# A change to a kernel

A Trainium2 kernel in Tile. Each change is traced through the code before it is run; then its result is given, and at the end why.

## The inputs

From the reference program:

~~~python
D_MODEL = 1024
BATCH = 1
SEQ = 512
DEPTH = 2
CHUNK = 64
Q_BLOCK = 128
D_MIX = D_MODEL
SSD_WIDTH = D_MIX // 2
SSD_HEAD_DIM = 64
SSD_HEADS = SSD_WIDTH // SSD_HEAD_DIM
SSD_GROUPS = 2
SSD_HPG = SSD_HEADS // SSD_GROUPS
SSD_STATE = 128
SSD_CONV = 4
SSD_CONV_DIM = SSD_WIDTH + 2 * SSD_GROUPS * SSD_STATE
SSD_IN = SSD_WIDTH + SSD_CONV_DIM + SSD_HEADS
FOX_WIDTH = D_MIX // 4
FOX_HEAD_DIM = 64
FOX_HEADS = FOX_WIDTH // FOX_HEAD_DIM
FOX_IN = 3 * FOX_WIDTH + FOX_HEADS
SCONV_WIDTH = D_MIX - SSD_WIDTH - FOX_WIDTH
SCONV_K = 3
SCONV_IN = 3 * SCONV_WIDTH
D_IN_PROJ = SSD_IN + FOX_IN + SCONV_IN
D_FF = 2816
ALPHA = (2 * DEPTH) ** 0.25
BETA = (8 * DEPTH) ** -0.25
LN_EPS = 1e-5
RMS_EPS = 1e-5
N_SUB = 3
kernel_name = "hybrid_ssd_fox_shortconv_macaron_deepnorm_adaln"
_first_inputs = setup_inputs
_narrow_inputs = setup_inputs
~~~

The reference program's inputs, by name, type and shape:

~~~text
x: float32 [1, 512, 1024]
c: float32 [1, 1024]
ln_in_g: float32 [1024]
ln_in_b: float32 [1024]
ada_w: float32 [2, 1024, 9216]
ada_b: float32 [2, 9216]
ffn1_w_in: float32 [2, 1024, 5632]
ffn1_w_out: float32 [2, 2816, 1024]
mix_w_in: float32 [2, 1024, 3084]
mix_w_out: float32 [2, 1024, 1024]
ssd_conv_w: float32 [2, 4, 1024]
ssd_conv_b: float32 [2, 1024]
ssd_dt_bias: float32 [2, 8]
ssd_a_log: float32 [2, 8]
ssd_d: float32 [2, 8]
ssd_norm_g: float32 [2, 512]
fox_f_bias: float32 [2, 4]
sconv_w: float32 [2, 3, 256]
ffn2_w_in: float32 [2, 1024, 5632]
ffn2_w_out: float32 [2, 2816, 1024]
ln_g: float32 [2, 3, 1024]
ln_b: float32 [2, 3, 1024]
~~~

## The kernel

This version passes the check below. Parts that the changes do not touch are left out, as marked.

~~~python
from contextlib import ExitStack
import concourse.bass as bass
import concourse.tile as tile
from concourse import mybir
from concourse._compat import with_exitstack
from concourse.masks import make_identity
F32 = mybir.dt.float32
F32R = mybir.dt.float32r
BF16 = mybir.dt.bfloat16
AF = mybir.ActivationFunctionType
ALU = mybir.AluOpType
AX = mybir.AxisListType
P = 128
D = 1024
T = 512
NT = T // P
KD = D // P
DFF = 2816
NPAIR = DFF // 256
DEPTH = 2
ALPHA = (2 * DEPTH) ** 0.25
LN_EPS = 1e-5
RMS_EPS = 1e-5
NEG = -1.0e30
NLONG = 26
NTMP = 7
NW = 7
LAG = 3
WSZ = 1072
C_Z, C_XS, C_B, C_C, C_DT = 0, 512, 1024, 1280, 1536
C_Q, C_K, C_V, C_F = 1544, 1800, 2056, 2312
C_SB, C_SC, C_SX = 2316, 2572, 2828
class InOrder:
    def __init__(self, tc, eng):
        self.tc, self.eng, self.prev, self.on = tc, eng, None, False
    def __getattr__(self, name):
        f = getattr(self.eng, name)
        def call(*a, **k):
            ins = f(*a, **k)
            if self.on:
                if self.prev is not None:
                    issue_after(self.tc, ins, self.prev)
                self.prev = ins
            return ins
        return call
def issue_after(tc, ins, prev):
    tc.add_manual_dep(ins.ins, prev.ins.name,
                      mybir.DependencyInfo(mybir.DependencyClass.NoSync, mybir.DependencyReason.DATA),
                      reason="issue order")
@with_exitstack
def trunk(ctx, tc, x, c, ln_in_g, ln_in_b, ada_w, ada_b, ffn1_w_in, ffn1_w_out,
# ... lines 52 to 54 left out
    nc = tc.nc
    pool, sp = nc.gpsimd, nc.sync
    pe, dve, act = (InOrder(tc, e) for e in (nc.tensor, nc.vector, nc.scalar))
    const = ctx.enter_context(tc.tile_pool(name="const", bufs=1))
    rawp = ctx.enter_context(tc.tile_pool(name="rawp", bufs=2))
    adap = ctx.enter_context(tc.tile_pool(name="adap", bufs=2))
    whp = ctx.enter_context(tc.tile_pool(name="whp", bufs=NW))
    wlp = ctx.enter_context(tc.tile_pool(name="wlp", bufs=NW))
    lp = ctx.enter_context(tc.tile_pool(name="lp", bufs=NLONG))
    tp = ctx.enter_context(tc.tile_pool(name="tp", bufs=NTMP))
    hp = ctx.enter_context(tc.tile_pool(name="hp", bufs=1))
    sm = ctx.enter_context(tc.tile_pool(name="sm", bufs=3))
    psa = ctx.enter_context(tc.tile_pool(name="psa", bufs=4, space=bass.MemoryType.PSUM))
    psb = ctx.enter_context(tc.tile_pool(name="psb", bufs=4, space=bass.MemoryType.PSUM))
    def pa(shape, name):
        return psa.tile(shape, F32, tag="a", name=name)
    def pb(shape, name):
        return psb.tile(shape, F32, tag="b", name=name)
    def slot(shape, dt, name):
        return lp.tile(shape, dt, tag="s", name=name)
    def tmp(shape, name, dt=F32):
        return tp.tile(shape, dt, tag="t", name=name)
    def mm3(ps, lh, ll, rh, rl, first, last):
        pe.matmul(ps, ll, rh, start=first, stop=False)
        pe.matmul(ps, lh, rl, start=False, stop=False)
        pe.matmul(ps, lh, rh, start=False, stop=last)
    def after(ins, prev):
        if prev is not None:
            issue_after(tc, ins, prev)
    ident = const.tile([P, P], F32, name="ident")
    make_identity(nc, ident)
    ones = const.tile([P, P], F32, name="ones")
    pool.memset(ones, 1.0)
    mhalf = const.tile([P, 2], F32, name="mhalf")
    pool.memset(mhalf, -0.5)
    cT = const.tile([P, KD], F32, name="cT")
    xt = [const.tile([P, D], F32, name=f"x{t}") for t in range(NT)]
    def load_x(t):
        sp.dma_start(xt[t], x[0, t * P:(t + 1) * P, :])
    R_CW, R_CB, R_SW, NROW = 72, 104, 112, 118
    vT = [const.tile([P, NROW], F32, name=f"vT{l}") for l in range(DEPTH)]
    lnT = const.tile([P, 96], F32, name="lnT")
    firstT = const.tile([P, 32], F32, name="firstT")
    def rows_v(l):
        rows = slot([NROW, P], F32, f"rows{l}")
        act.dma_start(rows[0:72, :], ada_b[l].rearrange("(r p) -> r p", p=P))
        act.dma_start(rows[R_CW:R_CB, :], ssd_conv_w[l].rearrange("k (c p) -> (k c) p", p=P))
        act.dma_start(rows[R_CB:R_SW, :], ssd_conv_b[l].rearrange("(c p) -> c p", p=P))
        act.dma_start(rows[R_SW:NROW, :], sconv_w[l].rearrange("k (c p) -> (k c) p", p=P))
        return rows
    def rows_ln():
        rows = slot([96, P], F32, "rowsl")
        act.dma_start(rows[0:48, :], ln_g.rearrange("l j (r p) -> (l j r) p", p=P))
        act.dma_start(rows[48:96, :], ln_b.rearrange("l j (r p) -> (l j r) p", p=P))
        return rows
    def rows_first():
        rows = slot([32, P], F32, "rowsf")
        sp.dma_start(rows[0:16, :], ada_b[0, 0:2 * D].rearrange("(r p) -> r p", p=P))
        sp.dma_start(rows[16:24, :], ln_in_g.rearrange("(r p) -> r p", p=P))
        sp.dma_start(rows[24:32, :], ln_in_b.rearrange("(r p) -> r p", p=P))
        return rows
    def columns(dst, rows):
        n = rows.shape[0]
        ps = pb([P, n], f"pv_{dst.tensor.name}")
        pe.transpose(ps, rows, ident[0:n, 0:n])
        dve.tensor_copy(dst, ps)
    identb = const.tile([P, P], BF16, name="identb")
    onesr = const.tile([P, P], F32R, name="onesr")
    upper = const.tile([P, P], F32, name="upper")
    slowr = const.tile([P, P], F32R, name="slowr")
    slow = const.tile([P, P], F32, name="slow")
    selr = const.tile([100, 4, P], F32R, name="selr")
    negmb = const.tile([P, P], BF16, name="negmb")
    sgn12 = const.tile([P, 12], F32, name="sgn12")
    def masks():
        dve.tensor_copy(identb, ident)
        dve.tensor_copy(onesr, ones)
        pool.affine_select(upper, ones, pattern=[[1, P]], compare_op=ALU.is_ge, fill=0.0,
                           base=0, channel_multiplier=-1)
        pool.affine_select(slow, ones, pattern=[[-1, P]], compare_op=ALU.is_gt, fill=0.0,
                           base=0, channel_multiplier=1)
        dve.tensor_copy(slowr, slow)
        negm = tmp([P, P], "negm")
        pool.memset(negm, 0.0)
        dve.tensor_copy(selr, negm[0:100, 0:4].unsqueeze(2).to_broadcast([100, 4, P]))
        for o in (0, 32, 64, 96):
            dve.tensor_copy(selr[o:o + 4], ident[o:o + 4, o:o + 4].unsqueeze(2).to_broadcast([4, 4, P]))
        pool.affine_select(negm, negm, pattern=[[-1, P]], compare_op=ALU.is_ge, fill=NEG,
                           base=0, channel_multiplier=1)
        dve.tensor_copy(negmb, negm)
        pool.memset(sgn12[:, 0:4], -1.0)
        pool.memset(sgn12[:, 4:12], 1.0)
    bias12, na12, dbc = [], [], []
    def small_loads(l):
        b = const.tile([P, 12], F32, name=f"bias12{l}")
        sp.dma_start(b[:, 0:4], fox_f_bias[l].partition_broadcast(P))
        sp.dma_start(b[:, 4:12], ssd_dt_bias[l].partition_broadcast(P))
        bias12.append(b)
        na = const.tile([P, 12], F32, name=f"na12{l}")
        sp.dma_start(na[:, 4:12], ssd_a_log[l].partition_broadcast(P))
        pool.memset(na[:, 0:4], -1.0)
        na12.append(na)
        d = const.tile([P, 8], F32, name=f"dbc{l}")
        sp.dma_start(d, ssd_d[l].partition_broadcast(P))
        dbc.append(d)
    gates = {}
    aff = {}
    modA = [None] * 7
    modB = [None] * 7
    ln_done = [None]
    def ada_acc(l, col):
        w = ada_w[l].rearrange("(p k) f -> p k f", k=KD)
        acc = [slot([P, 512], F32, f"acc{l}_{col}_{h}") for h in range(2)]
        for k in range(KD):
            raw = adap.tile([P, D], F32, tag="ra", name=f"ra{l}_{col}_{k}")
            sp.dma_start(raw, w[:, k, col:col + D])
            for h in range(2):
                rk = raw[:, h * 512:(h + 1) * 512]
                if k == 0:
                    after(dve.tensor_scalar(acc[h], rk, cT[:, 0:1], None, op0=ALU.mult), ln_done[0])
                else:
                    dve.scalar_tensor_tensor(acc[h], rk, cT[:, k:k + 1], acc[h],
                                             op0=ALU.mult, op1=ALU.add)
            yield acc
        for _ in range(LAG):
            yield acc
    def new_mod(s):
        modA[s] = const.tile([P, KD], F32, name=f"modA{s}")
        modB[s] = const.tile([P, KD], F32, name=f"modB{s}")
    def mod_finish(s, a, b, psc, pss):
        l, j = divmod(s, 3)
        if s == 0:
            shift, scale, g, be = (firstT[:, r + a:r + b] for r in (0, 8, 16, 24))
        else:
            r = j * 24
            shift, scale = vT[l][:, r + a:r + b], vT[l][:, r + 8 + a:r + 8 + b]
            r = 8 * (s - 1)
            g, be = lnT[:, r + a:r + b], lnT[:, 48 + r + a:48 + r + b]
        sc, sh = modA[s][:, a:b], modB[s][:, a:b]
        mt = sm.tile([P, KD], F32, tag="mtmp", name="mtmp")[:, a:b]
        dve.scalar_tensor_tensor(sc, psc, 1.0, scale, op0=ALU.add, op1=ALU.add)
        dve.tensor_tensor(sh, pss, shift, ALU.add)
        dve.tensor_tensor(mt, sc, be, ALU.mult)
        dve.tensor_tensor(sh, sh, mt, ALU.add)
        dve.tensor_tensor(sc, sc, g, ALU.mult)
    def ada_ss(s):
# ... lines 201 to 203 left out
        for which in (1, 0):
            acc = None
            for acc in ada_acc(l, (j * 3 + which) * D):
                yield
            ps = pb([P, KD], f"pm{s}_{which}")
            for k in range(KD):
                pe.matmul(ps[:, k:k + 1], acc[k // 4][:, (k % 4) * P:(k % 4 + 1) * P], ones[:, 0:1],
                          start=True, stop=True)
            if which == 1:
                sc = sm.tile([P, KD], F32, tag="sc", name="sc", bufs=2)
# ... lines 214 to 217 left out
    FIRST = ((0, 4), (4, 2), (6, 2))
    def ada_first(part):
        w = ada_w[0].rearrange("(p k) f -> p k f", k=KD)
        kk, nk = FIRST[part]
        n = nk * P
        raws = []
        for which, pl, tag in ((1, whp, "wh"), (0, wlp, "wl")):
            c0 = which * D + kk * P
            for k in range(0, KD, 2):
                if part == 0:
                    raw = pl.tile([P, 2, n], F32, tag=tag, name=f"rf{part}_{which}_{k}")
# ... lines 229 to 233 left out
    def sum_first(part, raws):
        n = FIRST[part][1] * P
        acc = [None, None]
        for which in (1, 0):
            r = raws[(1 - which) * KD:(2 - which) * KD]
            a = acc[which] = tmp([P, n], f"af{part}_{which}")
            for k in range(KD):
                if k == 0:
                    dve.tensor_scalar(a, r[0], cT[:, 0:1], None, op0=ALU.mult)
                else:
                    dve.scalar_tensor_tensor(a, r[k], cT[:, k:k + 1], a, op0=ALU.mult, op1=ALU.add)
                yield acc
    def mod_first(part, acc):
        kk, nk = FIRST[part]
        ps = pb([P, 2, nk], f"pmf{part}")
        for which in (1, 0):
            for j in range(nk):
                pe.matmul(ps[:, which, j:j + 1], acc[which][:, j * P:(j + 1) * P], ones[:, 0:1],
                          start=True, stop=True)
        return lambda: mod_finish(0, kk, kk + nk, ps[:, 1], ps[:, 0])
    def ada_gate(s):
        l, j = divmod(s, 3)
        col = (j * 3 + 2) * D
        gate = [slot([P, 512], F32, f"gate{s}_{h}") for h in range(2)]
        for h in range(2):
            sp.dma_start(gate[h], ada_b[l, col + h * 512:col + h * 512 + 512].partition_broadcast(P))
        acc = None
        for acc in ada_acc(l, col):
            yield
        for h in range(2):
            hi, lo = tmp([P, 512], "gh", F32R), tmp([P, 512], "gl", F32R)
            act.activation(hi, acc[h], AF.Copy)
            dve.tensor_tensor(lo, acc[h], hi.bitcast(F32), ALU.subtract)
            yield
            ps = pb([P, 512], f"pg{s}_{h}")
            pe.matmul(ps, onesr, hi, start=True, stop=False)
            pe.matmul(ps, onesr, lo, start=False, stop=True)
            dve.tensor_tensor(gate[h], ps, gate[h], ALU.add)
        gates[s] = gate
    def ln_vectors(s):
        g, b = (ln_in_g, ln_in_b) if s == 0 else (ln_g[(s - 1) // 3, (s - 1) % 3], ln_b[(s - 1) // 3, (s - 1) % 3])
        for n, v in (("g", g), ("b", b)):
            for h in range(2):
                a = slot([P, 512], F32, f"ln{n}{s}_{h}")
                act.dma_start(a, v[h * 512:(h + 1) * 512].partition_broadcast(P))
                aff[s, n, h] = a
    pending = []
    credit = [0.0, 0.0]
    def begin(*gens):
        pending.extend(gens)
        credit[0] = 0.0
        credit[1] = len(pending) and 2.6 if len(gens) > 2 else 1.5
    def tick():
        credit[0] += credit[1]
        while pending and credit[0] >= 1:
            try:
                next(pending[0])
                credit[0] -= 1
            except StopIteration:
                pending.pop(0)
    def drain():
        while pending:
            try:
                next(pending[0])
            except StopIteration:
                pending.pop(0)
    def load(w, c0, r0, k, n, name):
        raw = rawp.tile([P, 2048], F32, tag="raw", name="r" + name)
        v = raw[:, :k * n].rearrange("p (k f) -> p k f", f=n)
        sp.dma_start(v, w[r0:r0 + k * P, c0:c0 + n].rearrange("(k p) f -> p k f", p=P))
        return v
    last = [None]
    def split(v, name):
        a, b = v.shape[1], v.shape[2]
        wh = whp.tile([P, WSZ], F32R, tag="wh", name="h" + name)[:, :a * b].rearrange("p (a b) -> p a b", b=b)
        wl = wlp.tile([P, WSZ], F32R, tag="wl", name="l" + name)[:, :a * b].rearrange("p (a b) -> p a b", b=b)
        after(act.activation(wh, v, AF.Copy), last[0])
        dve.tensor_tensor(wl, v, wh.bitcast(F32), ALU.subtract)
        return wh, wl
    def cols_unit(w, c0, name):
        v = load(w, c0, 0, KD, 256, name)
        return [split(v[:, :, j * P:(j + 1) * P], f"{name}_{j}") for j in range(2)]
    def rows_unit(w, r0, c0, nk, name):
        v = load(w, c0, r0, nk, 512, name)
        return [split(v[:, 2 * j:2 * j + 2, :], f"{name}_{j}") for j in range(nk // 2)]
    hT = [None, None]
    def new_hT(s):
        hT[0] = hp.tile([P, KD, T], F32R, tag="hh", name=f"hh{s}")
        hT[1] = hp.tile([P, KD, T], F32R, tag="hl", name=f"hl{s}")
    def ln_stat(t, h, st):
        dve.bn_stats(st[:, h, :], xt[t][:, h * 512:(h + 1) * 512])
    def new_st(t):
        return sm.tile([P, 2, 6], F32, tag=f"st{t}", name=f"st{t}", bufs=1)
    def ln_mr(st):
        mv = sm.tile([P, 2], F32, tag="mv", name="mv")
        dve.bn_aggr(mv, st)
        ve = sm.tile([P, 1], F32, tag="ve", name="ve")
        dve.tensor_scalar(ve, mv[:, 1:2], LN_EPS, None, op0=ALU.add)
        rs = sm.tile([P, 1], F32, tag="rs", name="rs")
        pool.tensor_tensor(rs, ve, mhalf[:, 0:1], ALU.pow)
        return mv[:, 0:1], rs
    def finish(t, st):
        mu, rs = ln_mr(st)
        for h in range(2):
            hs = slice(h * 512, (h + 1) * 512)
            xh = xt[t][:, hs]
            dve.scalar_tensor_tensor(xh, xh, mu, aff[6, "g", h], op0=ALU.subtract, op1=ALU.mult)
            dve.scalar_tensor_tensor(xh, xh, rs, aff[6, "b", h], op0=ALU.mult, op1=ALU.add)
            sp.dma_start(out[0, t * P:(t + 1) * P, hs], xh)
    def ln_norm(t, st):
        mu, rs = ln_mr(st)
        dve.tensor_scalar(xt[t], xt[t], mu, rs, op0=ALU.subtract, op1=ALU.mult)
    def modulate(s, t, qq=(0, 1)):
        ts = slice(t * P, (t + 1) * P)
        for q in qq:
            qs = slice(q * 4, q * 4 + 4)
            ps = pb([P, 4, P], f"ptr{s}_{t}_{q}")
            for k in range(4):
                kk = q * 4 + k
                pe.transpose(ps[:, k, :], xt[t][:, kk * P:(kk + 1) * P], ident)
            hf = tmp([P, 4, P], f"hf{s}_{t}_{q}")
            for k in range(4):
                kk = q * 4 + k
                act.activation(hf[:, k, :], ps[:, k, :], AF.Identity,
                               scale=modA[s][:, kk:kk + 1], bias=modB[s][:, kk:kk + 1])
            act.activation(hT[0][:, qs, ts], hf, AF.Copy)
            ln_done[0] = dve.tensor_tensor(hT[1][:, qs, ts], hf, hT[0][:, qs, ts].bitcast(F32), ALU.subtract)
    def transpose_first(kk):
        ps = pb([P, T], f"ptr0_{kk}")
        for t in range(NT):
            pe.transpose(ps[:, t * P:(t + 1) * P], xt[t][:, kk * P:(kk + 1) * P], ident)
        return ps
    def modulate_first(kk, ps):
        hf = tmp([P, T], f"hf0_{kk}")
        act.activation(hf, ps, AF.Identity, scale=modA[0][:, kk:kk + 1], bias=modB[0][:, kk:kk + 1])
        act_last[0] = act.activation(hT[0][:, kk, :], hf, AF.Copy)
        yield
        ln_done[0] = dve.tensor_tensor(hT[1][:, kk, :], hf, hT[0][:, kk, :].bitcast(F32), ALU.subtract)
    act_last = [None]
    st0 = [new_st(t) for t in range(NT)]
    def ln_in(t):
        ln_stat(t, 0, st0[t])
        yield
        ln_stat(t, 1, st0[t])
        mu, rs = ln_mr(st0[t])
        yield
        nb = sm.tile([P, 1], F32, tag="nb", name="nb")
        dve.scalar_tensor_tensor(nb, mu, -1.0, rs, op0=ALU.mult, op1=ALU.mult)
        act.activation(xt[t], xt[t], AF.Identity, scale=rs, bias=nb)
        yield
    def start():
# ... lines 385 to 401 left out
        def go(part, n):
            for _ in range(n):
                acc[part] = next(sums[part])
        units, banks, trs = [[], [], []], [], {}
        def lo(which, j):
            units[which].append(split(v[which][:, :, j * P:(j + 1) * P], f"{("i0_0_0", "i0_0_1", "i0_1_0")[which]}_{j}"))
        def mod(kk, *between):
            m = modulate_first(kk, trs[kk])
            next(m)
            for f in between:
                f()
            for _ in m:
                pass
        def products(k, whiches=(0, 1)):
            for which in whiches:
                for j in range(2):
                    wh, wl = units[which][j]
                    mm3(banks[which][j], wh[:, k, :], wl[:, k, :],
                        hT[0][:, k, :], hT[1][:, k, :], k == 0, k == KD - 1)
        def transposes(*kks):
            for kk in kks:
                trs[kk] = transpose_first(kk)
# ... lines 424 to 478 left out
        products(7)
        for e in (pe, dve, act):
            e.on = False
        last[0] = act_last[0]
        return banks, units[2]
    def x_affine(s, eng):
        ln_vectors(s)
        for t in range(NT):
            for h in range(2):
                xh = xt[t][:, h * 512:(h + 1) * 512]
                eng.tensor_tensor(xh, xh, aff[s, "g", h], ALU.mult)
                eng.tensor_tensor(xh, xh, aff[s, "b", h], ALU.add)
    def fold(s, ps, t, h, first, half):
        hs = slice(h * 512, (h + 1) * 512)
        gy = tmp([P, 512], "gy")
        if half:
            dve.scalar_tensor_tensor(gy, ps, 0.5, gates[s][h], op0=ALU.mult, op1=ALU.mult)
        else:
            dve.tensor_tensor(gy, ps, gates[s][h], ALU.mult)
        if first:
            dve.scalar_tensor_tensor(xt[t][:, hs], xt[t][:, hs], ALPHA, gy,
                                     op0=ALU.mult, op1=ALU.add)
        else:
            dve.tensor_tensor(xt[t][:, hs], xt[t][:, hs], gy, ALU.add)
    def by_token(ah, al):
        return lambda t: (ah[:, t * P:(t + 1) * P], al[:, t * P:(t + 1) * P])
    def ffn(s, w_in, w_out):
        for gi, grp in enumerate((range(0, 6), range(6, NPAIR))):
            acts = []
            for jp in grp:
                units, banks = [], []
                for which in range(2):
                    if s > 0 or jp > 0:
                        units.append(next_unit if (s, jp, which) == (0, 1, 0) else cols_unit(w_in, which * DFF + jp * 256, f"i{s}_{jp}_{which}"))
                        banks.append([pa([P, T], f"pf{s}_{jp}_{which}_{j}") for j in range(2)])
                    tick()
# ... lines 515 to 520 left out
                for (ka, kb, a, b, j, which) in order:
                    wh, wl = units[which][j]
                    for k in range(ka, kb):
                        mm3(banks[which][j][:, a:b], wh[:, k, :], wl[:, k, :],
                            hT[0][:, k, a:b], hT[1][:, k, a:b], k == 0, k == KD - 1)
                for j in range(2):
                    sg = tmp([P, T], "sg")
                    act.activation(sg, banks[0][j], AF.Silu)
                    af = tmp([P, T], "af")
                    dve.tensor_tensor(af, sg, banks[1][j], ALU.mult)
                    ah = slot([P, T], F32R, f"ah{s}_{jp}_{j}")
                    al = slot([P, T], F32R, f"al{s}_{jp}_{j}")
                    act.activation(ah, af, AF.Copy)
                    dve.tensor_tensor(al, af, ah.bitcast(F32), ALU.subtract)
                    acts.append(by_token(ah, al))
                if jp == 1:
                    x_affine(s, pool)
                    if s == 0:
                        masks()
                        rows = [(vT[0], rows_v(0)), (vT[1], rows_v(1)), (lnT, rows_ln())]
                        small_loads(0)
                        small_loads(1)
                if s == 0 and jp == 3:
                    for r in rows:
                        columns(*r)
            last = gi == 1
            if last:
                if s == 5:
                    ln_vectors(6)
            out_proj(s, w_out, grp[0] * 256, acts, True, not last, last)
    def out_proj(s, w_out, r0, acts, half, first, last):
        n = len(acts)
        st = [new_st(t) for t in range(NT)] if last else None
        if last and s < 5:
            new_hT(s + 1)
        for h in range(2):
            ws = []
            for a in range(0, n, 4):
                for wh, wl in rows_unit(w_out, r0 + a * P, h * 512, min(4, n - a), f"o{s}_{r0}_{h}_{a}"):
                    ws += [(wh[:, k, :], wl[:, k, :]) for k in range(2)]
                tick()
            banks = [(pa, pb)[h]([P, 512], f"po{s}_{r0}_{h}_{t}") for t in range(NT)]
            def go(ks, t):
                for k in ks:
                    mm3(banks[t], *acts[k](t), *ws[k], k == 0, k == n - 1)
            nhead = n if not (last and h == 1) else max(0, n - 10)
            for k in range(nhead):
                for t in range(NT):
                    go((k,), t)
            for t in range(NT):
                go(range(nhead, n), t)
                fold(s, banks[t], t, h, first, half)
# ... lines 573 to 583 left out
            if last and h == 1 and s < 5:
                modulate(s + 1, NT - 1)
    def mixer(s, l):
        w_in, w_out = mix_w_in[l], mix_w_out[l]
        def feat(c0, name, epi, halves=False):
            us = cols_unit(w_in, c0, name)
            banks = [pa([P, T], f"pj{name}_{j}") for j in range(2)]
            for (a, b) in (((0, 256), (256, 512)) if halves else ((0, 512),)):
                for j in range(2):
                    wh, wl = us[j]
                    for k in range(KD):
                        mm3(banks[j][:, a:b], wh[:, k, :], wl[:, k, :],
                            hT[0][:, k, a:b], hT[1][:, k, a:b], k == 0, k == KD - 1)
            for j in range(2):
                epi(j, banks[j])
        v_l = vT[l]
        def conv_silu(ci, dst):
            def epi(j, ps):
                cc = ci + j
                w = lambda k: v_l[:, R_CW + k * 8 + cc:R_CW + k * 8 + cc + 1]
                acc = slot([P, T], F32, f"cv{s}_{cc}")
                act.activation(acc, ps, AF.Identity, scale=w(3), bias=v_l[:, R_CB + cc:R_CB + cc + 1])
                for sh in (1, 2, 3):
                    dve.scalar_tensor_tensor(acc[:, sh:], ps[:, :T - sh], w(3 - sh), acc[:, sh:],
                                             op0=ALU.mult, op1=ALU.add)
                silus.append(act.activation(acc, acc, AF.Silu))
                dst[cc] = acc
            return epi
        xbc = {}
        silus = []
        v0 = sm.tile([P, NT, 12], F32, tag="v0", name="v0", bufs=1)
        us = []
        for u in range(2):
            raw = rawp.tile([P, 2048], F32, tag="raw", name=f"rm{s}v{u}")
            v = raw[:, 0:4 * 268].rearrange("p (k f) -> p k f", f=268)
            rs = slice(u * 512, (u + 1) * 512)
            sp.dma_start(v[:, :, 0:260], w_in[rs, C_V:C_V + 260].rearrange("(k p) f -> p k f", p=P))
            sp.dma_start(v[:, :, 260:268], w_in[rs, C_DT:C_DT + 8].rearrange("(k p) f -> p k f", p=P))
            us.append(split(v, f"m{s}v{u}"))
        vv = []
        for t in range(NT):
            ts = slice(t * P, (t + 1) * P)
            ps = pa([P, 268], f"pv{s}_{t}")
            for k in range(KD):
                wh, wl = us[k // 4]
                mm3(ps, hT[0][:, k, ts], hT[1][:, k, ts], wh[:, k % 4, :], wl[:, k % 4, :],
                    k == 0, k == KD - 1)
            dve.tensor_tensor(v0[:, t, :], ps[:, 256:268], bias12[l], ALU.add)
            if t % 2 == 0:
                vv.append(slot([P, 2, 256], F32, f"v{s}_{t}"))
            act.activation(vv[-1][:, t % 2, :], ps[:, 0:256], AF.Copy)
        feat(C_B, f"m{s}b", conv_silu(4, xbc), halves=True)
        feat(C_C, f"m{s}c", conv_silu(6, xbc), halves=True)
        x_affine(s, pool)
        feat(C_XS, f"m{s}x0", conv_silu(0, xbc))
        feat(C_XS + 256, f"m{s}x1", conv_silu(2, xbc))
        btok = []
        for tt in range(2):
            ps = pb([P, 2, 2, P], f"pbt{s}_{tt}")
            for t in range(2):
                for g in range(2):
                    o = (2 * tt + t) * P
                    pe.transpose(ps[:, t, g, :], xbc[4 + g][:, o:o + P], ident)
            b = slot([P, 2, 2, P], F32, f"btok{s}_{tt}")
            act.activation(b, ps, AF.Copy)
            btok.append(b)
        def s48(name):
            return sm.tile([P, NT, 12], F32, tag=name, name=name, bufs=1)
        def b48(v):
            return v[:, None, :].to_broadcast([P, NT, 12])
        av, ee, zz, z2, pp_, dt = (s48(n) for n in ("av", "ee", "zz", "z2", "ppl", "dt"))
        dve.tensor_tensor(v0, v0, b48(sgn12), ALU.mult)
        dve.scalar_tensor_tensor(av, v0, -1.0, v0, op0=ALU.mult, op1=ALU.max)
        ei = act.activation(ee, av, AF.Exp, scale=-1.0)
        for si in silus:
            after(ei, si)
        after(act.activation(na12[l][:, 4:12], na12[l][:, 4:12], AF.Exp), ei)
        dve.tensor_scalar(na12[l][:, 4:12], na12[l][:, 4:12], -1.0, None, op0=ALU.mult)
        dve.tensor_scalar(av, ee, 2.0, None, op0=ALU.add)
        dve.reciprocal(av, av)
        dve.tensor_tensor(zz, ee, av, ALU.mult)
        dve.tensor_tensor(z2, zz, zz, ALU.mult)
        dve.tensor_scalar(pp_, z2, 1.0 / 17, None, op0=ALU.mult)
        for m in (15, 13, 11, 9, 7, 5, 3):
            dve.scalar_tensor_tensor(pp_, pp_, 1.0 / m, z2, op0=ALU.add, op1=ALU.mult)
        dve.scalar_tensor_tensor(pp_, pp_, 1.0, zz, op0=ALU.add, op1=ALU.mult)
        dve.tensor_scalar(v0, v0, 0.0, None, op0=ALU.max)
        dve.scalar_tensor_tensor(dt, pp_, 2.0, v0, op0=ALU.mult, op1=ALU.add)
        a12 = s48("a12")
        dve.tensor_tensor(a12, dt, b48(na12[l]), ALU.mult)
        dt8 = dt[:, :, 4:12]
        ah, al = s48("a12h"), s48("a12l")
        dve.tensor_copy(ah.bitcast(F32R), a12)
        dve.tensor_tensor(al.bitcast(F32R), a12, ah, ALU.subtract)
        psc = pb([P, 3, NT, 8], f"pcs{s}")
        for i, m in enumerate((upper, ones, slow)):
            pe.matmul(psc[:, i], m, a12[:, :, 4:12], start=True, stop=True)
        edec = sm.tile([P, 3, NT, 8], F32, tag="edec", name="edec", bufs=1)
        act.activation(edec, psc, AF.Exp)
        psf = pb([P, NT, 4], f"pcf{s}")
        pe.matmul(psf, upper, a12[:, :, 0:4], start=True, stop=False)
        for j in range(1, NT):
            pe.matmul(psf[:, j:, :], ones, a12[:, 0:NT - j, 0:4], start=False, stop=j == NT - 1)
        cf = tmp([P, NT, 100], "cf")
        pool.memset(cf, 0.0)
        for o in (0, 32, 64, 96):
            dve.tensor_scalar(cf[:, :, o:o + 4], psf, -1.0, None, op0=ALU.mult)
        psr = pb([100, T], f"pcr{s}")
        for t in range(NT):
            pe.transpose(psr[:, t * P:(t + 1) * P], cf[:, t, :], ident)
        ncf = slot([100, T], F32R, "ncf")
        dve.tensor_copy(ncf, psr)
        for o in (32, 96):
            dve.tensor_tensor(ncf[o:o + 4], psr[o:o + 4], ncf[o:o + 4].bitcast(F32), ALU.subtract)
        xdt, xd = [], []
        for t in range(NT):
            ts = slice(t * P, (t + 1) * P)
            ps = pb([P, 8, 64], f"pxt{s}_{t}")
            for cc in range(4):
                pe.transpose(ps[:, 2 * cc:2 * cc + 2, :], xbc[cc][:, ts], ident)
            if t % 2 == 0:
                xp = adap.tile([P, 2, 8, 64], F32, tag="ra", name=f"xdt{s}_{t}")
            a = xp[:, t % 2]
            b = slot([P, 8, 64], F32, f"xd{s}_{t}")
            dve.tensor_tensor(a, ps, dt8[:, t, :].unsqueeze(2).to_broadcast([P, 8, 64]), ALU.mult)
            dve.tensor_tensor(b, ps, dbc[l].unsqueeze(2).to_broadcast([P, 8, 64]), ALU.mult)
            xdt.append(a)
            xd.append(b)
        zs = []
        def z_proj():
            ws = []
            for u in range(2):
                for wh, wl in rows_unit(w_in, u * 512, C_Z, 4, f"m{s}z{u}"):
                    ws += [(wh[:, k, :], wl[:, k, :]) for k in range(2)]
            banks = [pa([P, 512], f"pz{s}_{t}") for t in range(NT)]
            for t in range(NT):
                ts = slice(t * P, (t + 1) * P)
                for k in range(KD):
                    mm3(banks[t], hT[0][:, k, ts], hT[1][:, k, ts], *ws[k], k == 0, k == KD - 1)
            for t in range(NT):
                z = slot([P, 512], F32, f"zs{s}_{t}")
                act.activation(z, banks[t], AF.Tanh, scale=0.5)
                dve.scalar_tensor_tensor(z, z, 1.0, banks[t], op0=ALU.add, op1=ALU.mult)
                zs.append(z)
        state = []
        yT = []
        ngb_t = slot([P, 512], F32, f"ngb{s}")
        sp.dma_start(ngb_t, ssd_norm_g[l].partition_broadcast(P))
        ms = [None] * NT
        def ssd_decay(i):
            ts = slice(i * P, (i + 1) * P)
            pcb = pb([P, 2, P], f"pbc{s}_{i}")
            for g in range(2):
                pe.matmul(pcb[:, g, :], xbc[4 + g][:, ts], xbc[6 + g][:, ts], start=True, stop=True)
            cbm = tmp([P, 2, P], "cbm")
            dve.tensor_tensor(cbm, pcb, upper[:, None, :].to_broadcast([P, 2, P]), ALU.mult)
            ms[i] = []
            for g in range(2):
                pd = pb([P, 4, P], f"pd{s}_{i}_{g}")
                for n, src in enumerate((ah, al)):
                    am = tmp([P, 4, P], f"am{s}_{i}_{g}_{n}", F32R)
                    pool.tensor_tensor(am, src[:, i, 4 + 4 * g:8 + 4 * g].unsqueeze(2).to_broadcast([P, 4, P]),
                                       upper[:, None, :].to_broadcast([P, 4, P]), ALU.mult)
                    pe.matmul(pd, slowr, am, start=n == 0, stop=n == 1)
                m = tmp([P, 4, P], f"m{s}_{i}_{g}")
                act.activation(m, pd, AF.Exp)
                dve.tensor_tensor(m, m, cbm[:, g:g + 1, :].to_broadcast([P, 4, P]), ALU.mult)
                ms[i].append(m)
        def ssd_state(i):
            xw = tmp([P, 8, 64], f"xw{s}_{i}")
            dve.tensor_tensor(xw, xdt[i], edec[:, 2, i, :].unsqueeze(2).to_broadcast([P, 8, 64]), ALU.mult)
            pss = pb([P, 8, 64], f"pss{s}_{i}")
            for g in range(2):
                pe.matmul(pss[:, 4 * g:4 * g + 4, :], btok[i // 2][:, i % 2, g, :],
                          xw[:, 4 * g:4 * g + 4, :], start=True, stop=True)
            snew = slot([P, 8, 64], F32, f"st{s}_{i}")
            if i == 0:
                act.activation(snew, pss, AF.Copy)
            else:
                dve.tensor_tensor(snew, state[i - 1], edec[:, 1, i, :].unsqueeze(2).to_broadcast([P, 8, 64]),
                                  ALU.mult)
                dve.tensor_tensor(snew, snew, pss, ALU.add)
            state.append(snew)
        def ssd_y(i):
            ts = slice(i * P, (i + 1) * P)
            psy = pb([P, 8, 64], f"py{s}_{i}")
            for h in range(8):
                pe.matmul(psy[:, h, :], ms[i][h // 4][:, h % 4, :], xdt[i][:, h, :], start=True, stop=True)
            dve.tensor_tensor(xd[i], xd[i], psy, ALU.add)
            if i > 0:
                pso = pb([P, 8, 64], f"pyo{s}_{i}")
                for g in range(2):
                    pe.matmul(pso[:, 4 * g:4 * g + 4, :], xbc[6 + g][:, ts],
                              state[i - 1][:, 4 * g:4 * g + 4, :], start=True, stop=True)
                yo = tmp([P, 8, 64], f"yo{s}_{i}")
                dve.tensor_tensor(yo, pso, edec[:, 0, i, :].unsqueeze(2).to_broadcast([P, 8, 64]), ALU.mult)
                dve.tensor_tensor(xd[i], xd[i], yo, ALU.add)
        def ssd_out(i):
            y = xd[i].rearrange("p h d -> p (h d)")
            dve.tensor_tensor(y, y, zs[i], ALU.mult)
            ss = sm.tile([P, 2], F32, tag="ss", name="ss")
            sq = tmp([P, 512], "sq")
            for g in range(2):
                act.activation(sq[:, g * 256:(g + 1) * 256], y[:, g * 256:(g + 1) * 256], AF.Square,
                               scale=0.5, accum_out=ss[:, g:g + 1])
            dve.tensor_scalar(ss, ss, 1.0 / 256, RMS_EPS, op0=ALU.mult, op1=ALU.add)
            rs = sm.tile([P, 2], F32, tag="rs2", name="rs2")
            pool.tensor_tensor(rs, ss, mhalf, ALU.pow)
            for g in range(2):
                gs = slice(g * 256, (g + 1) * 256)
                dve.scalar_tensor_tensor(y[:, gs], y[:, gs], rs[:, g:g + 1], ngb_t[:, gs],
                                         op0=ALU.mult, op1=ALU.mult)
            ps = pb([P, 4, P], f"pyt{s}_{i}")
            for cc in range(4):
                pe.transpose(ps[:, cc, :], y[:, cc * P:(cc + 1) * P], ident)
            yf = tmp([P, 4, P], "yf")
            act.activation(yf, ps, AF.Copy, scale=0.5)
            yh = slot([P, 4, P], F32R, f"yh{s}_{i}")
            yl = slot([P, 4, P], F32R, f"yl{s}_{i}")
            act.activation(yh, yf, AF.Copy)
            dve.tensor_tensor(yl, yf, yh.bitcast(F32), ALU.subtract)
            yT.append((yh, yl))
        qT, kT = [], []
        def q_epi(j, ps):
            q = slot([P, T], F32, f"q{s}_{j}")
            act.activation(q, ps, AF.Copy, scale=0.125)
            qT.append(q)
        def k_epi(j, ps):
            k = slot([P, T], F32, f"k{s}_{j}")
            act.activation(k, ps, AF.Copy)
            kT.append(k)
        fT = []
        def attn(i):
# ... lines 817 to 819 left out
            def scores(h):
# ... lines 821 to 826 left out
                mx = sm.tile([P, 1], F32, tag="mx", name="mx")
# ... lines 828 to 830 left out
                sum_ = sm.tile([P, 1], F32, tag="sme", name="sme")
# ... lines 832 to 835 left out
            def values(h):
                pr, o = h // 2, (h % 2) * 64
                ps = pb([P, NT, P], f"pPT{s}_{i}_{h}")
                for j in range(i + 1):
                    pe.transpose(ps[:, j, :], probs[h][:, j * P:(j + 1) * P], ident)
                ptt = tmp([P, NT, P], "ptt")
                act.activation(ptt[:, :i + 1, :], ps[:, :i + 1, :], AF.Copy)
                for j in range(i + 1):
                    pe.matmul(pso[o:o + 64, pr, :], vv[j // 2][:, j % 2, h * 64:(h + 1) * 64],
                              ptt[:, j, :], start=j == 0, stop=j == i)
# ... lines 846 to 856 left out
        def c_epi(j, ps):
            t_ = slot([P, T], F32, f"sc{s}_{j}")
            act.activation(t_, ps, AF.Copy)
            cS.append(t_)
        def x_epi(j, ps):
            u = cS[j]
            dve.tensor_tensor(u, ps, u, ALU.mult)
            w = lambda k: v_l[:, R_SW + 2 * k + j:R_SW + 2 * k + j + 1]
            a = slot([P, T], F32, f"su{s}_{j}")
            dve.tensor_scalar(a, u, w(2), None, op0=ALU.mult)
            for sh in (1, 2):
                dve.scalar_tensor_tensor(a[:, sh:], u[:, :T - sh], w(2 - sh), a[:, sh:],
                                         op0=ALU.mult, op1=ALU.add)
            uS.append(a)
        def b_epi(j, ps):
            a = uS[j]
            dve.tensor_tensor(a, ps, a, ALU.mult)
            gh = slot([P, T], F32R, f"gh{s}_{j}")
            gl = slot([P, T], F32R, f"gl{s}_{j}")
            act.activation(gh, a, AF.Copy)
            dve.tensor_tensor(gl, a, gh.bitcast(F32), ALU.subtract)
            gT.append((gh, gl))
# ... lines 879 to 918 left out
_INS = ['x', 'c', 'ln_in_g', 'ln_in_b', 'ada_w', 'ada_b', 'ffn1_w_in', 'ffn1_w_out',
# ... lines 920 to 922 left out
_OUTS = [((1, 512, 1024), 'float32')]
def kernel(**inputs):
# ... lines 925 to 931 left out
    for name in _INS:
        a = _np.ascontiguousarray(inputs[name])
        arrays[f"in_{name}_dram"] = a
        args.append(nc.dram_tensor(f"in_{name}_dram", a.shape, _mybir.dt.from_np(a.dtype), kind="ExternalInput").ap())
    for i, (shape, dtype) in enumerate(_OUTS):
        dt = _mybir.dt.from_np(_np.dtype(dtype))
        args.append(nc.dram_tensor(f"out_{i}_dram", shape, dt, kind="ExternalOutput").ap())
# ... lines 939 to 944 left out
~~~

## The check

Each version is built for the chip and then run in the instruction-level simulator with its race detector on. The run must end, and the outputs must be finite and agree with the reference within bounds. A version can fail by a data race, a semaphore race, a deadlock, NaN or inf, wrong values, a read of memory that it has not written, or a refusal by the build. The simulator fills memory that was never written with NaN and refuses most reads of bytes that still belong to an earlier tile. Tile gives a tile its slot at its first write; tiles of one tag take their slots in the order in which the code first writes them, while other ready work may be reordered; a deadlock over slots is found when the kernel is built.

## Change 1, to the kernel above

~~~diff
--- before.py
+++ after.py
@@ -22,7 +22,7 @@
 LN_EPS = 1e-5
 RMS_EPS = 1e-5
 NEG = -1.0e30
-NLONG = 26
+NLONG = 20
 NTMP = 7
 NW = 7
 LAG = 3
@@ -152,6 +152,10 @@
         bias12.append(b)
         na = const.tile([P, 12], F32, name=f"na12{l}")
         sp.dma_start(na[:, 4:12], ssd_a_log[l].partition_broadcast(P))
+        e = act.activation(na[:, 4:12], na[:, 4:12], AF.Exp)
+        after(e, act_last[0])
+        act_last[0] = e
+        dve.tensor_scalar(na[:, 4:12], na[:, 4:12], -1.0, None, op0=ALU.mult)
         pool.memset(na[:, 0:4], -1.0)
         na12.append(na)
         d = const.tile([P, 8], F32, name=f"dbc{l}")
@@ -303,19 +307,19 @@
         sp.dma_start(v, w[r0:r0 + k * P, c0:c0 + n].rearrange("(k p) f -> p k f", p=P))
         return v
     last = [None]
-    def split(v, name):
+    def split(v, name, prev=None):
         a, b = v.shape[1], v.shape[2]
         wh = whp.tile([P, WSZ], F32R, tag="wh", name="h" + name)[:, :a * b].rearrange("p (a b) -> p a b", b=b)
         wl = wlp.tile([P, WSZ], F32R, tag="wl", name="l" + name)[:, :a * b].rearrange("p (a b) -> p a b", b=b)
         after(act.activation(wh, v, AF.Copy), last[0])
-        dve.tensor_tensor(wl, v, wh.bitcast(F32), ALU.subtract)
+        after(dve.tensor_tensor(wl, v, wh.bitcast(F32), ALU.subtract), prev)
         return wh, wl
     def cols_unit(w, c0, name):
         v = load(w, c0, 0, KD, 256, name)
         return [split(v[:, :, j * P:(j + 1) * P], f"{name}_{j}") for j in range(2)]
-    def rows_unit(w, r0, c0, nk, name):
+    def rows_unit(w, r0, c0, nk, name, prev=None):
         v = load(w, c0, r0, nk, 512, name)
-        return [split(v[:, 2 * j:2 * j + 2, :], f"{name}_{j}") for j in range(nk // 2)]
+        return [split(v[:, 2 * j:2 * j + 2, :], f"{name}_{j}", prev) for j in range(nk // 2)]
     hT = [None, None]
     def new_hT(s):
         hT[0] = hp.tile([P, KD, T], F32R, tag="hh", name=f"hh{s}")
@@ -530,7 +534,7 @@
                     dve.tensor_tensor(af, sg, banks[1][j], ALU.mult)
                     ah = slot([P, T], F32R, f"ah{s}_{jp}_{j}")
                     al = slot([P, T], F32R, f"al{s}_{jp}_{j}")
-                    act.activation(ah, af, AF.Copy)
+                    act_last[0] = act.activation(ah, af, AF.Copy)
                     dve.tensor_tensor(al, af, ah.bitcast(F32), ALU.subtract)
                     acts.append(by_token(ah, al))
                 if jp == 1:
@@ -607,6 +611,7 @@
                     dve.scalar_tensor_tensor(acc[:, sh:], ps[:, :T - sh], w(3 - sh), acc[:, sh:],
                                              op0=ALU.mult, op1=ALU.add)
                 silus.append(act.activation(acc, acc, AF.Silu))
+                after(silus[-1], exp_done)
                 dst[cc] = acc
             return epi
         xbc = {}
@@ -632,6 +637,50 @@
             if t % 2 == 0:
                 vv.append(slot([P, 2, 256], F32, f"v{s}_{t}"))
             act.activation(vv[-1][:, t % 2, :], ps[:, 0:256], AF.Copy)
+        def s48(name):
+            return sm.tile([P, NT, 12], F32, tag=name, name=name, bufs=1)
+        def b48(v):
+            return v[:, None, :].to_broadcast([P, NT, 12])
+        av, ee, zz, z2, pp_, dt = (s48(n) for n in ("av", "ee", "zz", "z2", "ppl", "dt"))
+        dve.tensor_tensor(v0, v0, b48(sgn12), ALU.mult)
+        dve.scalar_tensor_tensor(av, v0, -1.0, v0, op0=ALU.mult, op1=ALU.max)
+        act.activation(ee, av, AF.Exp, scale=-1.0)
+        dve.tensor_scalar(av, ee, 2.0, None, op0=ALU.add)
+        dve.reciprocal(av, av)
+        dve.tensor_tensor(zz, ee, av, ALU.mult)
+        dve.tensor_tensor(z2, zz, zz, ALU.mult)
+        dve.tensor_scalar(pp_, z2, 1.0 / 17, None, op0=ALU.mult)
+        for m in (15, 13, 11, 9, 7, 5, 3):
+            dve.scalar_tensor_tensor(pp_, pp_, 1.0 / m, z2, op0=ALU.add, op1=ALU.mult)
+        dve.scalar_tensor_tensor(pp_, pp_, 1.0, zz, op0=ALU.add, op1=ALU.mult)
+        dve.tensor_scalar(v0, v0, 0.0, None, op0=ALU.max)
+        dve.scalar_tensor_tensor(dt, pp_, 2.0, v0, op0=ALU.mult, op1=ALU.add)
+        a12 = s48("a12")
+        dve.tensor_tensor(a12, dt, b48(na12[l]), ALU.mult)
+        dt8 = dt[:, :, 4:12]
+        ah, al = s48("a12h"), s48("a12l")
+        dve.tensor_copy(ah.bitcast(F32R), a12)
+        a_done = dve.tensor_tensor(al.bitcast(F32R), a12, ah, ALU.subtract)
+        psc = pb([P, 3, NT, 8], f"pcs{s}")
+        for i, m in enumerate((upper, ones, slow)):
+            pe.matmul(psc[:, i], m, a12[:, :, 4:12], start=True, stop=True)
+        edec = sm.tile([P, 3, NT, 8], F32, tag="edec", name="edec", bufs=1)
+        exp_done = act.activation(edec, psc, AF.Exp)
+        psf = pb([P, NT, 4], f"pcf{s}")
+        pe.matmul(psf, upper, a12[:, :, 0:4], start=True, stop=False)
+        for j in range(1, NT):
+            pe.matmul(psf[:, j:, :], ones, a12[:, 0:NT - j, 0:4], start=False, stop=j == NT - 1)
+        cf = tmp([P, NT, 100], "cf")
+        pool.memset(cf, 0.0)
+        for o in (0, 32, 64, 96):
+            dve.tensor_scalar(cf[:, :, o:o + 4], psf, -1.0, None, op0=ALU.mult)
+        psr = pb([100, T], f"pcr{s}")
+        for t in range(NT):
+            pe.transpose(psr[:, t * P:(t + 1) * P], cf[:, t, :], ident)
+        ncf = slot([100, T], F32R, "ncf")
+        dve.tensor_copy(ncf, psr)
+        for o in (32, 96):
+            dve.tensor_tensor(ncf[o:o + 4], psr[o:o + 4], ncf[o:o + 4].bitcast(F32), ALU.subtract)
         feat(C_B, f"m{s}b", conv_silu(4, xbc), halves=True)
         feat(C_C, f"m{s}c", conv_silu(6, xbc), halves=True)
         x_affine(s, pool)
@@ -647,54 +696,6 @@
             b = slot([P, 2, 2, P], F32, f"btok{s}_{tt}")
             act.activation(b, ps, AF.Copy)
             btok.append(b)
-        def s48(name):
-            return sm.tile([P, NT, 12], F32, tag=name, name=name, bufs=1)
-        def b48(v):
-            return v[:, None, :].to_broadcast([P, NT, 12])
-        av, ee, zz, z2, pp_, dt = (s48(n) for n in ("av", "ee", "zz", "z2", "ppl", "dt"))
-        dve.tensor_tensor(v0, v0, b48(sgn12), ALU.mult)
-        dve.scalar_tensor_tensor(av, v0, -1.0, v0, op0=ALU.mult, op1=ALU.max)
-        ei = act.activation(ee, av, AF.Exp, scale=-1.0)
-        for si in silus:
-            after(ei, si)
-        after(act.activation(na12[l][:, 4:12], na12[l][:, 4:12], AF.Exp), ei)
-        dve.tensor_scalar(na12[l][:, 4:12], na12[l][:, 4:12], -1.0, None, op0=ALU.mult)
-        dve.tensor_scalar(av, ee, 2.0, None, op0=ALU.add)
-        dve.reciprocal(av, av)
-        dve.tensor_tensor(zz, ee, av, ALU.mult)
-        dve.tensor_tensor(z2, zz, zz, ALU.mult)
-        dve.tensor_scalar(pp_, z2, 1.0 / 17, None, op0=ALU.mult)
-        for m in (15, 13, 11, 9, 7, 5, 3):
-            dve.scalar_tensor_tensor(pp_, pp_, 1.0 / m, z2, op0=ALU.add, op1=ALU.mult)
-        dve.scalar_tensor_tensor(pp_, pp_, 1.0, zz, op0=ALU.add, op1=ALU.mult)
-        dve.tensor_scalar(v0, v0, 0.0, None, op0=ALU.max)
-        dve.scalar_tensor_tensor(dt, pp_, 2.0, v0, op0=ALU.mult, op1=ALU.add)
-        a12 = s48("a12")
-        dve.tensor_tensor(a12, dt, b48(na12[l]), ALU.mult)
-        dt8 = dt[:, :, 4:12]
-        ah, al = s48("a12h"), s48("a12l")
-        dve.tensor_copy(ah.bitcast(F32R), a12)
-        dve.tensor_tensor(al.bitcast(F32R), a12, ah, ALU.subtract)
-        psc = pb([P, 3, NT, 8], f"pcs{s}")
-        for i, m in enumerate((upper, ones, slow)):
-            pe.matmul(psc[:, i], m, a12[:, :, 4:12], start=True, stop=True)
-        edec = sm.tile([P, 3, NT, 8], F32, tag="edec", name="edec", bufs=1)
-        act.activation(edec, psc, AF.Exp)
-        psf = pb([P, NT, 4], f"pcf{s}")
-        pe.matmul(psf, upper, a12[:, :, 0:4], start=True, stop=False)
-        for j in range(1, NT):
-            pe.matmul(psf[:, j:, :], ones, a12[:, 0:NT - j, 0:4], start=False, stop=j == NT - 1)
-        cf = tmp([P, NT, 100], "cf")
-        pool.memset(cf, 0.0)
-        for o in (0, 32, 64, 96):
-            dve.tensor_scalar(cf[:, :, o:o + 4], psf, -1.0, None, op0=ALU.mult)
-        psr = pb([100, T], f"pcr{s}")
-        for t in range(NT):
-            pe.transpose(psr[:, t * P:(t + 1) * P], cf[:, t, :], ident)
-        ncf = slot([100, T], F32R, "ncf")
-        dve.tensor_copy(ncf, psr)
-        for o in (32, 96):
-            dve.tensor_tensor(ncf[o:o + 4], psr[o:o + 4], ncf[o:o + 4].bitcast(F32), ALU.subtract)
         xdt, xd = [], []
         for t in range(NT):
             ts = slice(t * P, (t + 1) * P)
@@ -713,7 +714,7 @@
         def z_proj():
             ws = []
             for u in range(2):
-                for wh, wl in rows_unit(w_in, u * 512, C_Z, 4, f"m{s}z{u}"):
+                for wh, wl in rows_unit(w_in, u * 512, C_Z, 4, f"m{s}z{u}", a_done):
                     ws += [(wh[:, k, :], wl[:, k, :]) for k in range(2)]
             banks = [pa([P, 512], f"pz{s}_{t}") for t in range(NT)]
             for t in range(NT):
@@ -746,7 +747,10 @@
                                        upper[:, None, :].to_broadcast([P, 4, P]), ALU.mult)
                     pe.matmul(pd, slowr, am, start=n == 0, stop=n == 1)
                 m = tmp([P, 4, P], f"m{s}_{i}_{g}")
-                act.activation(m, pd, AF.Exp)
+                ei = act.activation(m, pd, AF.Exp)
+                if i == 0:
+                    for si in silus:
+                        after(ei, si)
                 dve.tensor_tensor(m, m, cbm[:, g:g + 1, :].to_broadcast([P, 4, P]), ALU.mult)
                 ms[i].append(m)
         def ssd_state(i):
~~~

### Trace

**Step 1. Hunks in order.**
- `NLONG` goes from 26 to 20: pool `lp`, tag "s".
- `small_loads` gains an `AF.Exp` on ScalarE and a multiply by -1 on VectorE, both on `na[:, 4:12]`; `act_last[0]` is moved.
- `split` and `rows_unit` take `prev`; the `wl` subtract gets an edge from it.
- `ffn` stores the `ah` copy in `act_last[0]`.
- `conv_silu` puts each Silu behind `exp_done`.
- The block of `dt`, `a12`, `edec`, `cf` and `ncf` moves from after `btok` to after the `vv` loop, without its `na12` lines.
- `z_proj` passes `a_done`.
- `ssd_decay(0)` puts its Exp behind all `silus`.

**Step 2. `na12`.** Does someone still turn `a_log` into -exp(a_log)? `sp.dma_start(na[:, 4:12], ...)` writes eight columns, the new Exp and multiply rewrite them in place, and `pool.memset(na[:, 0:4], -1.0)` fills the other four. Columns 0:4 and 4:12 are disjoint. In the mixer the Exp and negation are deleted, so each runs once per layer. `a12` reads `na12[l]`, appended at `na12.append(na)`. These are tracked tile accesses, so Tile supplies the waits. The values agree.

**Step 3. `act_last`.** Is the edge from a ScalarE instruction that precedes it? `small_loads(0)` runs in `if jp == 1` of s = 0, after `act_last[0] = act.activation(ah, ...)` for jp = 1, j = 1. `small_loads(1)` chains behind the first Exp. Both point backward. `last[0] = act_last[0]` sits at the end of `start`. Where `start` is called is left out; the shown edges themselves form no cycle.

**Step 4. Names in the moved block.** `v0` is written for all four t by `dve.tensor_tensor(v0[:, t, :], ps[:, 256:268], ...)` before the block. `sgn12`, `upper`, `ones`, `slow` and `ident` come from `masks` or from the start. `exp_done` is bound before the first `feat` call, so the closure finds it. `dt8`, `ah`, `al` and `edec` keep their names for the `xdt` loop, `ssd_decay`, `ssd_state` and `ssd_y`. `edec` has `bufs=1`; its previous layer's readers precede it in code and Tile tracks them. This closes.

**Step 5. Edges on ScalarE and VectorE.** Can `exp_done` before Silu and Silu before the decay Exp form a cycle? `exp_done` needs `psc`, which needs `a12` and `v0`, none of which needs a Silu. The decay Exp comes after all eight `silus`. `a_done` needs `a12` alone. No cycle. The PSUM tiles `pcs`, `pcf` and `pcr` are three tag "b" tiles, released by `edec`, `cf` and `ncf`. `psf` keeps its accumulation group: one `start=True` over the whole tile, then accumulating products. Its readers are VectorE, legal for PSUM. The one added memory cost is `ncf` living longer.

**Step 6. Slots of tag "s" in `ffn`.** How many are live at once in group 0? `range(0, 6)` has six jp, and each makes two `ah` and two `al` of `[P, T]`:
- jp = 0: 4 tiles, acts 0 and 1.
- jp = 2: 12 tiles in total.
- jp = 4: 20 tiles in total.
- jp = 5: 24 tiles in total, acts 0 to 11.

All are kept in `acts` until `out_proj(s, w_out, grp[0] * 256, acts, ...)`, which reads every one for h = 0 and again for h = 1. `gates[s]` adds two tiles, read by every `fold`. That is 24 + 2 = 26, exactly the old `NLONG`. With 20 slots and two held by the gates, 18 remain: acts 0 to 8 fit, and acts 9, 10 and 11 wait. Without the gates, acts 10 and 11 still wait.

**Step 7. Can a slot come free?** Acts 0 is released only after its h = 1 products. In code order, h = 0 must finish k = 9, 10, 11 first, which need the waiting tiles. Straight order is therefore a cycle: the `ah` of acts 9 waits for acts 0; acts 0 waits for h = 1; h = 1 stands behind h = 0.

Reordering might escape. The h = 1 banks are `pb`, separate from the `pa` banks of h = 0. h = 0 takes six of the seven weight slots, so the seventh could hold the first h = 1 weight tile, covering k = 0 and 1. Running those for four t would free acts 0 and 1. This needs every earlier tag "b" tile to be served. Ticks in `out_proj` may start another `ada_acc`, whose `acc` slots come after acts 11; if its `pm` or `pg` bank also comes before the h = 1 banks, the escape closes. The generator schedule and part of `ada_acc`'s callers are left out, so the escape is neither proved nor excluded.

**Step 8. Group 1.** Five jp give 20 tiles plus two gates, 22 against 20. The same straight-order cycle arises: acts 9 waits for a release made by h = 1. It again depends on out-of-order products.

**Step 9. Mixer.** After `xd` and `ngb_t`, the live tiles are: `vv` 2, `ncf` 1, `xbc[4..7]` 4, `btok` 2, `xd` 4, `ngb` 1, total 14; gates bring 16. Four remain. z brings `zs` 4, total 20. `q` and `k` bring 4 more and `vv`, `ncf`, `q`, `k` stay until the last `attn`. If attention goes first, 14 + 2 + 4 = 20 are held before any attention output, and those of the state pass cannot be freed without later slots (`zs`, `st`). If z and the state pass go first, `ssd_out(0)` releases `zs` and `xd` 0 without a new slot, so it can creep forward. The call order and `attn`'s slot use are left out, but the pool is full either way. At the end, `yT` (8) and `gT` (4) with gates make 14 before the attention outputs.

**Step 10. Space.** `lp` shrinks by six tiles of 2048 bytes, and no pool grows. No refusal over space.

**Step 11. Weighing.** The moved chain, the ordering edges and the `na12` rewrite all close. The pool cut does not: a group keeps 24 tiles plus gates where 20 slots exist, at the first `ffn`. Only far-reaching reordering of PE products could save each place, and the mixer adds a second tight one. The forecast is a slot deadlock found at the build.

Verdict before the run: it deadlocks (chance of passing: 10 in 100).

### Result

The version deadlocked.

~~~text
DeadlockException: Deadlock detected!
Tile ah0_10_0_2638 (needed by I-2640, InstActivation from kernel.py::39) is waiting for a slot of tag 's' of pool 'lp' (bufs=20); all of that tag's slots are held by ah0_6_0_2018, ah0_6_1_2026, ah0_7_0_2170, ah0_7_1_2178, ah0_8_0_2331, ah0_8_1_2339, ah0_9_0_2487, ah0_9_1_2495, al0_6_0_2019, al0_6_1_2027, al0_7_0_2171, al0_7_1_2179, al0_8_0_2332, al0_8_1_2340, al0_9_0_2488, al0_9_1_2496, gate0_0_520, gate0_1_521, gate1_0_1460, gate1_1_1461.
Tile hm1v1_3123 (needed by I-3125, InstActivation from kernel.py::39) is waiting for a slot of tag 'wh' of pool 'whp' (bufs=7); all of that tag's slots are held by hm1v0_3116, ho0_1536_0_8_0_2678, ho0_1536_1_0_0_2824, ho0_1536_1_0_1_2828, ho0_1536_1_4_0_2834, ho0_1536_1_4_1_2838, ho0_1536_1_8_0_2844.
Tile rm1c_3413 (needed by I-3414, InstDMACopy from kernel.py::307) is waiting for a slot of tag 'raw' of pool 'rawp' (bufs=2); all of that tag's slots are held by rm1b_3293, rm1v1_3120.
If the tiles on a line above must be live at the same time, raise bufs= for their tag or give some of them another tag.
  line 943, in kernel: with _tile.TileContext(nc) as tc:
~~~

## Trying a fix

Step 8 found it: `NLONG = 20` cannot hold group 1. `ah0_10_0` waits behind sixteen activation tiles, jp 6 to 9, plus four slots of `gate0` and `gate1`, two more than that step counted. The `whp` and `rawp` lines likely follow. Restoring `NLONG = 26` supplies the slots.

~~~diff
--- before.py
+++ after.py
@@ -23,5 +23,5 @@
 RMS_EPS = 1e-5
 NEG = -1.0e30
-NLONG = 20
+NLONG = 26
 NTMP = 7
 NW = 7
~~~

Group 0 needs 24 activation tiles plus two gates, 26. Group 1 needs 20 plus four gates, 24, and at s = 5 the straight-order count is 20 plus two gates plus four tiles of `ln_vectors(6)`, 26. Six slots of 2048 bytes return to the total that already fitted. The new risk is the hidden mixer: `ncf` is now held through the convolutions, and its order edges were never exercised. About 21 tiles there should fit, so passing is likely. Chance of passing: 88 in 100.

The patched version passed the check.

The run confirms that 26 slots end the deadlock and that the moved chain passes with them; no chip ran it. It cures the fault and gives up the whole cut of `lp`. "Group 0 needs" 26 is only the straight-order count: the failing build got past that group with 20. "About 21 tiles" in the mixer rests on left-out lines.

## Why change 1 failed

Rule, from `lp.tile(shape, dt, tag="s", name=name)`: a tile of tag "s" waits until one of `NLONG` slots is released, so the tiles that a later pass holds together must fit.

In the second group they cannot leave early. With ten acts and `last`, `nhead` for h = 1 is `max(0, n - 10)` = 0, so in code order token 0 takes all ten acts before the later tokens start, and the last pair's tiles are wanted before the first pair's are free. That the tag "b" banks also come in this order is likely; some of those lines are left out. Before the change, 26 slots covered the 20 activation tiles and the four of the gates.

On a chip. The build stops while the instructions are being ordered, so no program exists and nothing reaches a chip.

The trace in hindsight. Steps 6 to 8 decided it, by the cut of the pool, but the place ranked first was wrong. Step 8, "plus two gates, 22 against 20": the next sublayer's gate is held too, so 24 against 20. Step 8, "acts 9 waits": sixteen slots hold acts 0 to 7, so acts 8 waits already. Step 8, "It again depends on out-of-order products", holds, but the escape weighed for the first group likely does not carry over, since h = 1 of this group takes all k per token, whereas the first group goes k by k over the tokens.

Step 11 names "24 tiles plus gates", the first group. The failing build got beyond it with 20 slots, so an escape of the kind doubted in step 7 exists there. Steps 7 and 9 rested on left-out lines. The patched version settles the mixer's fit at 26; at 20 no run reached a verdict on it.

To carry over. When a change lowers the slot count of a shared tag, count for each group every tile read by a later pass, including gates already made for the next sublayer. Then check from the order of that pass whether any tile can be released before the last one is written.
